# A change to a kernel

A Trainium2 kernel in raw Bass. Each change is traced through the code before it is run; then its result is given, and at the end why.

## The inputs

From the reference program:

~~~python
D_MODEL = 1024
BATCH = 1
SEQ = 256
DEPTH = 1
CHUNK = 64
NORM_EPS = 1e-5
SB_HEADS = 8
SB_HEAD_DIM = 64
SB_WIDTH = SB_HEADS * SB_HEAD_DIM
Q_BLOCK = 128
POOL_WINDOWS = (2, 4, 8, 16)
POOL_GROUPS = len(POOL_WINDOWS)
POOL_GROUP_DIM = 128
POOL_WIDTH = POOL_GROUPS * POOL_GROUP_DIM
MIX_WIDTH = SB_WIDTH + POOL_WIDTH
IN_PROJ_WIDTH = 3 * SB_WIDTH + POOL_WIDTH
N_EXPERTS = 32
TOP_K = 4
D_FF = D_MODEL
SWIGLU_LIMIT = 7.0
SWIGLU_ALPHA = 1.702
EXPERT_BLOCK = 256
kernel_name = "stickbreak_pool_hybrid_moe"
_drawn_inputs = setup_inputs
def setup_inputs(seed: int = 0) -> dict:
    key = jax.random.key(seed)
    ks = jax.random.split(key, 17)
    f32 = jnp.float32
    nrm = lambda k, shape, s: jax.random.normal(k, shape, f32) * s
    L = DEPTH
    return {
        "x": jax.random.normal(ks[0], (BATCH, SEQ, D_MODEL), f32),
        "norm1_g": 1.0 + nrm(ks[1], (L, D_MODEL), 0.02),
        "w_in": nrm(ks[2], (L, D_MODEL, IN_PROJ_WIDTH), D_MODEL ** -0.5),
        "sb_norm_g": 1.0 + nrm(ks[3], (L, SB_WIDTH), 0.02),
        "w_pool": nrm(ks[4], (L, POOL_GROUPS, POOL_GROUP_DIM, POOL_GROUP_DIM), POOL_GROUP_DIM ** -0.5),
        "pool_scale": 1.0 + nrm(ks[5], (L, POOL_GROUPS, POOL_GROUP_DIM), 0.02),
        "w_out": nrm(ks[6], (L, MIX_WIDTH, D_MODEL), MIX_WIDTH ** -0.5),
        "norm2_g": 1.0 + nrm(ks[7], (L, D_MODEL), 0.02),
        "w_router": nrm(ks[8], (L, D_MODEL, N_EXPERTS), D_MODEL ** -0.5),
        "b_router": nrm(ks[9], (L, N_EXPERTS), 0.01),
        "w_gate_up": nrm(ks[10], (L, N_EXPERTS, D_MODEL, 2 * D_FF), D_MODEL ** -0.5),
        "b_gate_up": nrm(ks[11], (L, N_EXPERTS, 2 * D_FF), 0.02),
        "w_down": nrm(ks[12], (L, N_EXPERTS, D_FF, D_MODEL), D_FF ** -0.5),
        "b_down": nrm(ks[13], (L, N_EXPERTS, D_MODEL), 0.02),
        "final_norm_g": 1.0 + nrm(ks[14], (D_MODEL,), 0.02),
    }
def setup_inputs(seed=0):
    import zlib
    import numpy as np
    out = dict(_drawn_inputs(seed))
    spreads = {}
    factors = {'b_router': 2.869, 'b_gate_up': 6.653, 'b_down': 7.547, 'final_norm_g': 2.869}
    for name, (base, spread) in spreads.items():
        noise = np.random.default_rng([zlib.crc32(name.encode()), seed]).standard_normal(out[name].shape)
        drawn = base * np.exp(spread * noise) if base else spread * noise
        out[name] = __import__('jax').numpy.asarray(drawn.astype(out[name].dtype))
    for name, factor in factors.items():
        out[name] = (out[name] * factor).astype(out[name].dtype)
    return out
~~~

## The kernel

This version passes the check below. Parts that the changes do not touch are left out, as marked.

~~~python
from contextlib import ExitStack
import concourse.bass as bass
from concourse import mybir
F32 = mybir.dt.float32
I32 = mybir.dt.int32
BF16 = mybir.dt.bfloat16
ALU = mybir.AluOpType
ACT = mybir.ActivationFunctionType
AX_X = mybir.AxisListType.X
P = 128
EPS = 1e-5
TOP_K = 4
# ... lines 13 to 18 left out
def build(nc, x, norm1_g, w_in, sb_norm_g, w_pool, pool_scale, w_out, norm2_g, w_router, b_router,
          w_gate_up, b_gate_up, w_down, b_down, final_norm_g, out):
    _, S, D = x.shape
# ... lines 22 to 25 left out
    _, NG, GC, _ = w_pool.shape
    HD = 64
    TT = S // P
    KD = D // P
    KF = F // P
    NPAIR = SBW // P
    HALF = 512
    assert (S, D, F, NIN, NE, SBW, NG, GC) == (256, 1024, 1024, 2048, 32, 512, 4, 128)
    CHUNK = 2048
    RING = 16
    UP_CHUNKS = KD
    DOWN_CHUNKS = KF // 2
    PER_EXPERT = UP_CHUNKS + DOWN_CHUNKS
    BODY = 4
    PAIRS = 5
    FIRST = 2 + 2 * PAIRS
    NLOOP = (NE - FIRST) // BODY
    PER_PAIR, PER_BODY = 2 * PER_EXPERT, BODY * PER_EXPERT
    EXTRA = 6
    PLACES = RING + EXTRA
    FRONT, LATE = [12, 13, 14, 15, 0, 1], [RING + 4, RING + 5]
    BACK = [*range(2, 8), *range(RING, RING + 4), *range(8, 12)]
    ONCE, SIXTH, ONCE_PLACE = 7, 6, PLACES
# ... lines 49 to 55 stand in the diff
        if stage == "first":
            return FIRST_PLACES[n]
        if stage == "pair":
            return PAIR_PLACES[n // 2] + n % 2
        return ROUND[n // 2 % len(ROUND)] + n % 2
    SINGLE = range(20, 24)
    SINGLE_LOAD = 0
    FIRST_PAIR = [(r, c) for r in range(2) for c in range(UP_CHUNKS)]
    FIRST_PAIR += [(r, UP_CHUNKS + c) for r in range(2) for c in range(DOWN_CHUNKS)]
    def first_signals(pair, chunks=PER_PAIR):
        return sum(FIRST_PLACES[n] // 2 == pair for n in range(chunks)
                   if n not in (SIXTH, ONCE) and (n in SINGLE or n % 2 == 0))
    def pair_signals(pair, loads=LAST + 1):
        return sum(PAIR_PLACES[p] // 2 == pair for p in range(loads))
    def signals(pair):
        return (first_signals(pair) + PAIRS * pair_signals(pair)
                + (PAIR_PLACES[SINGLE_LOAD] // 2 == pair))
    def loads_of(n, stage):
        pair = slot_of(n, stage) // 2
        if stage == "first":
            return first_signals(pair, (n | 1) + 1)
# ... lines 77 to 85 stand in the diff
        "wgu": w_gate_up.rearrange("l e d f -> (l e d) f"),
        "wd": w_down.rearrange("l e f d -> (l e f) d"),
        "bgu": b_gate_up.rearrange("l e (r c) -> (l e) r c", c=HALF),
    }
    with ExitStack() as ctx:
        def sb(name, shape, dt=F32):
            return ctx.enter_context(nc.sbuf_tensor(name, shape, dt))
        def sem(name):
            return ctx.enter_context(nc.semaphore(name))
        ring = sb("ring", [P, RING * CHUNK])
        w_qk = ring[:, 0:4 * CHUNK].rearrange("p (k n) -> p k n", k=KD)
        w_v = ring[:, 4 * CHUNK:6 * CHUNK].rearrange("p (k n) -> p k n", k=KD)
        w_u = ring[:, 6 * CHUNK:8 * CHUNK].rearrange("p (k n) -> p k n", k=KD)
        w_o = ring[:, 8 * CHUNK:12 * CHUNK].rearrange("p (k n) -> p k n", k=KD)
        WO_ROWS = (4, 6, 0, 2)
        xres = sb("xres", [P, TT, D])
        late = sb("late", [P, 2 * CHUNK])
        xn = late[:, 0:CHUNK].rearrange("p (a b) -> p a b", a=TT)
# ... lines 104 to 106 left out
        fgrow = late[:, CHUNK:CHUNK + D]
# ... lines 108 to 110 left out
        def part(lo, n, a=None):
            v = area[:, lo:lo + n]
            return v if a is None else v.rearrange("p (a b) -> p a b", a=a)
        hT = part(0, KD * S, KD)
        mixT = [xn[:, 1, S * j:S * (j + 1)] for j in range(4)] + [part(S * j, S) for j in range(4)]
        qkT = part(2048, 2048, 8)
        vtok = part(4096, TT * SBW, TT)
        uT = part(5120, NG * (S + 16), NG)
        lw = [part(6208 + 768 * i, 768, 2) for i in range(2)]
        aw = [part(7744 + 768 * i, 768, 2) for i in range(2)]
        win = [part(9280 + 272 * i, 272) for i in range(2)]
        sq = part(9824, S)
        h2T = part(0, KD * S, KD)
        xT = part(0, 1024, KD)
# ... lines 125 to 131 stand in the diff
            c = HALF * (r ^ half)
            return wide[half * SLOTS:(half + 1) * SLOTS, c:c + HALF]
        hidT_all = wide[:].rearrange("p (a b) -> p a b", a=KF)
        wpool = sb("wpool", [P, NG, GC])
        hidT = wpool[:]
        small = wpool[:].rearrange("p g c -> p (g c)")
        def table(lo, n):
            return small[:, TT * lo:TT * (lo + n)].rearrange("p (a b) -> p a b", a=TT)
        lg, lgr = table(0, NE + 4), table(36, NE + 4)
        mask, ex, exm, top8 = table(72, NE), table(104, NE), table(136, NE), table(168, 8)
        wrouter = sb("wrouter", [P, KD, NE])
# ... lines 143 to 149 left out
        ident = sb("ident", [P, P])
        masks = sb("masks", [P, 4 * P])
        negtri, negones, before, headmean = [masks[:, P * i:P * (i + 1)] for i in range(4)]
# ... lines 153 to 160 left out
        gateT, bdown, fg = xT[:, 0:2, :], wrouter[:].rearrange("p k e -> p (k e)"), vecs[0:8, :]
        many = [part(0, 4 * S, 4), masks[:].rearrange("p (a b) -> p a b", a=2),
# ... lines 163 to 166 left out
        rank = sb("rank", [P, TT, NE + 2])
        gtab = sb("gtab", [P, TT, NE // 2 + 1, 3])
        stat = sb("stat", [P, 24])
        negtop, epsc, most, info = stat[:, 16:18], stat[:, 18:19], stat[0:1, 19:21], stat[:, 21:24]
        flag = sb("flag", [1, 2], I32)
        acc = ctx.enter_context(nc.psum_tensor("acc", [P, TT, D], F32))
        bank = [acc[:, b // 2, (b % 2) * HALF:(b % 2 + 1) * HALF] for b in range(4)]
        bank += [ctx.enter_context(nc.psum_tensor(f"bank{i}", [P, HALF], F32)) for i in range(4, 8)]
# ... lines 175 to 182 stand in the diff
        wpool_in, wrouter_in, brow_in, bdown_in, fg_in = map(
            sem, ("wpool_in", "wrouter_in", "brow_in", "bdown_in", "fg_in"))
        wqk_in = [sem(f"wqk_in{i}") for i in range(8)]
        wv_in, wu_in, wout_in = sem("wv_in"), sem("wu_in"), sem("wout_in")
        six_in, once_in, swap_in = map(sem, ("six_in", "once_in", "swap_in"))
        chunk_in = [sem(f"chunk_in{i}") for i in range(PLACES // 2)]
        pickr_ok, diag_ok, lg_s = map(sem, ("pickr_ok", "diag_ok", "lg_s"))
        bias_in = sem("bias_in")
        chunks_used = sem("chunks_used")
# ... lines 192 to 208 left out
        wo_ok, x2_ok = sem("wo_ok"), sem("x2_ok")
# ... lines 210 to 224 left out
        sum_ok, fsq, frt, finv, fmul, fin, fin_a = map(
            sem, ("sum_ok", "fsq", "frt", "finv", "fmul", "fin", "fin_a"))
        def once_half(gu):
            return wide[:] if gu == 0 else part(1024, 1024)
        def pair_place(slot):
            if slot >= RING + 4:
                return late[:]
# ... lines 232 to 237 stand in the diff
            if slot == ONCE_PLACE:
                return once_half(gu)[:, half * HALF:(half + 1) * HALF]
            lo = gu * F + half * HALF
            return place(slot)[:, lo:lo + HALF]
        def down_w(slot, s, half):
            lo = s * D + half * HALF
            return place(slot)[:, lo:lo + HALF]
        OUT_PARTS = [(0, 0, 0, HALF), (0, 1, HALF, HALF), (1, 2, 0, HALF), (1, 3, HALF, 2 * P),
                     (1, 7, HALF + 2 * P, 2 * P)]
        def head_rms(j):
# ... lines 248 to 255 stand in the diff
        block = ctx.enter_context(nc.Block())
        @block.sync
        def _(sp):
            for tt in range(TT):
                sp.dma_start(xres[:, tt, :], x[0, tt * P:(tt + 1) * P, :]).then_inc(x_in[tt], 16)
            for k in range(KD):
                sp.dma_start(w_qk[:, k, :], w_in[0, k * P:(k + 1) * P, 0:2 * SBW]).then_inc(
                    wqk_in[k], 16)
            for w, col, done in ((w_v, 2 * SBW, wv_in), (w_u, 3 * SBW, wu_in)):
                for c in range(2):
                    sp.dma_start(w[:, 4 * c:4 * c + 4, :],
                                 w_in[0, c * HALF:(c + 1) * HALF, col:col + SBW].rearrange(
                                     "(k p) n -> p k n", p=P)).then_inc(done, 16)
            for c in range(4):
                row = WO_ROWS[c] * P
                sp.dma_start(w_o[:, 2 * c:2 * c + 2, :],
                             w_out[0, row:row + 2 * P, :].rearrange("(s p) n -> p s n", s=2)
                             ).then_inc(wout_in, 16)
            def load_two(e, c, s):
                src = rows_of(e, c, 2)
                dst = pair_place(s).rearrange("p (s f) -> p s f", s=src.shape[1])
                sp.dma_start(dst, src).then_inc(chunk_in[s // 2], 16)
            def load_one(e, c, s, done=None):
                src = rows_of(e, c, 1)
                dst = place(s).rearrange("p (s f) -> p s f", s=src.shape[1])
                sp.dma_start(dst, src).then_inc(chunk_in[s // 2] if done is None else done, 16)
            def load_once(gu):
                sp.dma_start(once_half(gu).unsqueeze(1),
                             rows_of(*FIRST_PAIR[ONCE], 1)[:, :, gu * F:(gu + 1) * F]).then_inc(once_in, 16)
            def free_first(n):
                s = slot_of(n, "first")
                if 0 <= s < 4:
                    sp.wait_ge(qk_ok, 1)
                elif s == 4:
                    sp.wait_ge(v_ok, 1)
                elif s == 6:
                    sp.wait_ge(u_ok, 2)
                elif s == RING:
                    sp.wait_ge(z_ok, NPAIR)
                    sp.wait_ge(o_ok, NPAIR)
                    sp.wait_ge(pool_ok, 2)
                elif s == RING + 2:
                    sp.wait_ge(ms_ok, NPAIR)
                elif s in (8, 10):
                    sp.wait_ge(wo_half, 1 + (s - 8) // 2)
                elif s == 11:
                    sp.wait_ge(wo_ok, 4)
                elif s == RING + 4:
                    sp.wait_ge(ssq, 6)
            def chunk(n):
                return FIRST_PAIR[n]
            def load_pair(e, p):
                load_two(e + p // 6, p % 6 * 2, PAIR_PLACES[p])
            def first_loads():
                load_one(*chunk(SIXTH), RING + 5, six_in)
                for n in (0, 2, 4, *range(8, 20, 2)):
                    free_first(n)
                    load_two(*chunk(n), slot_of(n, "first"))
                load_once(0)
                for n in (20, 21, 22):
                    free_first(n)
                    load_one(*chunk(n), slot_of(n, "first"))
                sp.wait_ge(lg_ok, 2)
                load_once(1)
                for h in range(2):
                    sp.wait_ge(chunks_used, h + 1)
                    load_one(2, h, PAIR_PLACES[0] + h)
                for p in range(1, LAST):
                    sp.wait_ge(chunks_used, 1 + max(n for n in range(PER_PAIR)
                                                    if FIRST_PLACES[n] // 2 == PAIR_PLACES[p] // 2))
                    load_pair(2, p)
                    if p == 2:
                        sp.wait_ge(chunks_used, SIXTH + 1)
                        load_one(*chunk(23), RING + 5)
            def pair_loads(e):
                for p in range(LAST + 1):
                    sp.wait_ge(chunks_used, e * PER_EXPERT + (2 * p + 2))
                    if p == SHARED:
                        load_pair(e, LAST)
                    elif p == LAST:
# ... lines 336 to 353 stand in the diff
                pair_loads(i * 2 + 2)
            ring_loads()
            for r in range(1, BODY):
                load_expert(FIRST + r, r * PER_EXPERT, max(0, RING - PER_EXPERT) if r == 1 else 0)
            with sp.Fori(0, NLOOP - 2) as i:
                for r in range(BODY):
                    load_expert(i * BODY + (FIRST + BODY + r), r * PER_EXPERT)
            base = NE - BODY
            for r in range(2):
                load_expert(base + r, r * PER_EXPERT)
# ... lines 364 to 370 stand in the diff
                else:
                    for n in range(2):
                        sp.wait_ge(chunks_used, base + m + n + 1 - RING)
                        src = rows_of(NE - 1, c + n, 1)
                        dst = place(slot_of(m) + n).rearrange("p (s f) -> p s f", s=src.shape[1])
                        sp.dma_start(dst, src).then_inc(
                            last_in[(m - LAST_SINGLE) // 2] if n else chunk_in[slot_of(m) // 2], 16)
            sp.wait_ge(fin, 1)
            sp.dma_start(out[0, 0:P, :], xn[:, 0, :]).then_inc(out_done, 16)
            sp.wait_ge(fin, 2)
            sp.dma_start(out[0, P:2 * P, HALF:D], xn[:, 1, HALF:D]).then_inc(out_done, 16)
            sp.wait_ge(out_done, 48)
        @block.gpsimd
        def _(pool):
            g = nc.gpsimd
            g.memset(ident[:], 0.0).then_inc(pool_c, 1)
# ... lines 387 to 389 left out
            g.affine_select(ident[:], ident[:], compare_op=ALU.not_equal, fill=1.0, base=0,
                            pattern=[[-1, P]], channel_multiplier=1).then_inc(consts, 1)
            g.affine_select(negtri[:], negtri[:], compare_op=ALU.is_ge, fill=0.0, base=0,
                            pattern=[[-1, P]], channel_multiplier=1).then_inc(consts, 1)
            g.affine_select(before[:], before[:], compare_op=ALU.is_gt, fill=0.0, base=0,
                            pattern=[[1, P]], channel_multiplier=-1).then_inc(consts, 1)
            g.iota(iota[:], pattern=[[1, S]], base=0, channel_multiplier=0,
                   allow_small_or_imprecise_dtypes=True).then_inc(iota_f, 1)
            g.iota(row_of[:], pattern=[[-32, 2]], base=0, channel_multiplier=1,
                   allow_small_or_imprecise_dtypes=True).then_inc(row_c, 1)
            for tt in range(TT):
                g.iota(gtab[:, tt, :, 2], pattern=[[0, NE // 2 + 1]], base=tt * P,
# ... lines 402 to 408 left out
            for gr in range(NG):
                pool.wait_ge(u_c, gr // 2 + 1)
                src = uT[:, gr, :]
                for lev in range(gr + 1):
# ... lines 413 to 417 left out
                    dst = win[lev % 2]
                    g.tensor_tensor(dst[:, 16:16 + S], src[:, 16:16 + S], src[:, 16 - w:16 - w + S],
                                    ALU.add).then_inc(win_add, 1)
                    n += 1
                    src = dst
        @block.scalar
        def _(act):
            a = nc.scalar
            for i, (src, lo, n) in enumerate(((norm1_g, 0, 8), (sb_norm_g, 8, 4),
# ... lines 427 to 433 stand in the diff
            for tt in range(TT):
                act.wait_ge(tr, 2 * tt + 2)
                for k in range(4):
                    a.activation(hT[:, 4 + k, tt * P:(tt + 1) * P],
                                 bank[5 + 2 * tt][:, k * P:(k + 1) * P], ACT.Copy,
                                 scale=G1[:, 4 + k:5 + k]).then_inc(tr_a, 1)
            for tt in range(TT):
                a.activation(xn[:, tt, :], xres[:, tt, :], ACT.Square,
                             accum_out=stat[:, tt:tt + 1]).then_inc(ssq, 1)
                act.wait_ge(ssq, tt + 1)
# ... lines 444 to 451 stand in the diff
            def softplus_exp(j):
                t = lw[j % 2]
                act.wait_ge(z_ok, j + 1)
                if j >= 2:
                    act.wait_ge(zc_ok, j - 1)
                for h in range(2):
                    a.activation(t[:, h, :], bank[2 * (j % 2) + h][:, 0:384], ACT.Abs).then_inc(t1, 1)
# ... lines 459 to 512 left out
            for r in range(4):
                act.dma_start(bias[32 * r:32 * (r + 1), :], rows["bgu"][:, r, :]).then_inc(bias_in, 16)
            act.wait_ge(x2_ok, 2)
            a.activation(xn[:, 0, :], xres[:, 0, :], ACT.Square, accum_out=stat[:, 4:5]).then_inc(ssq, 1)
            act.wait_ge(ssq, 3)
            a.activation(stat[:, 6:7], stat[:, 4:5], ACT.Sqrt, scale=1.0 / D, bias=epsc[:]).then_inc(rtd, 1)
            act.wait_ge(x2_ok, 3)
# ... lines 520 to 522 left out
            a.activation(stat[:, 9:10], stat[:, 5:6], ACT.Copy, scale=1.0 / D, bias=EPS).then_inc(ssq, 1)
# ... lines 524 to 526 left out
            act.wait_ge(x2_ok, 5)
            a.activation(xn[:, 1, HALF:D], xres[:, 1, HALF:D], ACT.Square,
                         accum_out=stat[:, 8:9]).then_inc(ssq, 1)
            act.wait_ge(ssq, 6)
            a.activation(stat[:, 7:8], stat[:, 8:9], ACT.Sqrt, scale=1.0 / D,
# ... lines 532 to 550 left out
            def fast_hidden(e, dst=hidT):
                act.wait_ge(hT_ok, e + 1)
                a.activation(dst, BG[:].rearrange("p (j t) -> p j t", j=4), ACT.Copy).then_inc(hT_c, 1)
            def rows_out(used, r):
                act.wait_ge(chunks_used, used)
                lo = (r % 2) * SLOTS
                a.activation(ypair[lo:lo + SLOTS, 0:HALF], BY[0:SLOTS, :], ACT.Copy).then_inc(y_lo, 1)
            def fast_expert(e, r, gains=False):
# ... lines 559 to 562 left out
                rows_out((e + 1) * PER_EXPERT, r)
            with act.If(crowded):
# ... lines 565 to 575 left out
                def swap(n):
                    act.dma_start(place(RING + 4).rearrange("p (s f) -> p s f", s=1 if n == ONCE else 2),
                                  rows_of(*FIRST_PAIR[n], 1)).then_inc(swap_in, 16)
                act.wait_ge(chunk_in[(RING + 4) // 2], 16)
# ... lines 580 to 587 left out
            with act.Else():
# ... lines 589 to 593 left out
                rows_out(2 * UP_CHUNKS + DOWN_CHUNKS, 0)
                rows_out(2 * PER_EXPERT, 1)
# ... lines 596 to 606 left out
                act.wait_ge(chunks_used, NE * PER_EXPERT - DOWN_CHUNKS)
                a.activation(ylast(0, 0), BY[0:SLOTS, :], ACT.Copy).then_inc(y30, 1)
                act.wait_ge(chunks_used, NE * PER_EXPERT)
                a.activation(ylast(1, 0), BM[0:SLOTS, :], ACT.Copy).then_inc(y31, 1)
            for tt in range(TT):
# ... lines 612 to 617 left out
                a.activation(stat[:, 10 + tt:11 + tt], stat[:, 8 + tt:9 + tt], ACT.Sqrt,
                             scale=1.0 / D, bias=epsc[:]).then_inc(frt, 1)
# ... lines 620 to 625 left out
        def _(dve):
# ... lines 627 to 647 left out
            def choose_bias(e):
                return v.tensor_scalar(sel[:].rearrange("p (a b) -> p a b", a=2),
                                       row_of[:].unsqueeze(2).to_broadcast([P, 2, SLOTS]),
                                       iota[:, bass.ds(e, 1)], None, ALU.is_equal).then_inc(sel_ok, 1)
# ... lines 652 to 667 left out
            for tt in range(TT):
# ... lines 669 to 671 left out
                v.tensor_scalar(spread[tt], ident[:], stat[:, 2 + tt:3 + tt], -1.0, ALU.mult,
# ... lines 673 to 727 left out
            v.tensor_tensor(wrouter[:], wrouter[:], G2.unsqueeze(2).to_broadcast([P, KD, NE]),
# ... lines 729 to 731 left out
            v.reduce_sum(stack[:], ident[:].rearrange("p (a e) -> p e a", a=4), AX_X).then_inc(
# ... lines 733 to 760 left out
            def residual(n):
                tt, b, lo, w = OUT_PARTS[n]
                dve.wait_ge(wo_ok, max(1, n))
                v.tensor_tensor(xres[:, tt, lo:lo + w], xres[:, tt, lo:lo + w], bank[b][:, 0:w],
                                ALU.add).then_inc(x2_ok, 1)
# ... lines 766 to 815 left out
            def pick_rows(q, dst=pick):
                v.tensor_tensor(
                    dst.rearrange("p a (r s) -> p a r s", r=2),
                    iota[:, 1:SLOTS + 1].unsqueeze(1).unsqueeze(1).to_broadcast([P, TT, 2, SLOTS]),
                    rank[:, :, bass.ds(2 * q, 2)].unsqueeze(3).to_broadcast([P, TT, 2, SLOTS]),
# ... lines 821 to 846 left out
            def gathered(q, kh, ready, done, src=BM):
                dve.wait_ge(ready, q + 1)
                v.tensor_tensor(xT[:, 4 * kh:4 * kh + 4, :],
                                src[:].rearrange("p (k t) -> p k t", k=4),
# ... lines 851 to 864 left out
            def gathered_first(k, n, src, ready, nth, done):
                dve.wait_ge(ready, nth)
                lo = k % 4 * P
                v.tensor_tensor(xT[:, k:k + n, :],
                                src[:, lo:lo + n * P].rearrange("p (k t) -> p k t", k=n),
# ... lines 870 to 895 left out
            def swiglu(n, ready, gbank, ubank, gc, uc, sg, tm, hh, before_up=None):
                dve.wait_ge(ready[0], ready[1])
                v.tensor_scalar(gatec, gbank[:], LIMIT, None, ALU.min).then_inc(gc, 1)
                if before_up is not None:
# ... lines 900 to 915 left out
            def rows_out(e, r, used=None):
                dve.wait_ge(chunks_used, (e + 1) * PER_EXPERT if used is None else used)
                lo = (r % 2) * SLOTS
                v.tensor_copy(ypair[lo:lo + SLOTS, HALF:D], BY[SLOTS:P, :]).then_inc(y_hi, 1)
            def clamped(e, used):
                swiglu(e + 1, (chunks_used, used), BG, BU, gc_ok, uc_ok, sig_ok, t_ok, h_ok)
            def pair_before_last():
# ... lines 923 to 933 left out
                clamped(e, e * PER_EXPERT + UP_CHUNKS)
# ... lines 935 to 946 left out
                clamped(e, e * PER_EXPERT + UP_CHUNKS)
# ... lines 948 to 951 left out
            def last_pair():
                used = (NE - 2) * PER_EXPERT + UP_CHUNKS
                clamped(NE - 2, used)
                choose_bias(NE - 1)
                used += UP_CHUNKS
                clamped(NE - 1, used)
                dve.wait_ge(chunks_used, used + DOWN_CHUNKS)
                v.tensor_copy(ylast(0, 1), BY[SLOTS:P, :]).then_inc(y30, 1)
                dve.wait_ge(chunks_used, used + 2 * DOWN_CHUNKS)
                v.tensor_copy(ylast(1, 1), BM[SLOTS:P, :]).then_inc(y31, 1)
            def first_pair():
                pick_rows(1)
                swiglu(1, (chunks_used, UP_CHUNKS), BG, BU, gc_ok, uc_ok, sig_ok, t_ok, h_ok)
# ... lines 965 to 969 left out
                dve.wait_ge(chunks_used, UP_CHUNKS + 2)
                gate_rows()
                swiglu(2, (chunks_used, 2 * UP_CHUNKS), bank[0], bank[1], gc_ok, uc_ok, sig_ok, t_ok, h_ok)
                choose_bias(2)
                dve.wait_ge(bd_ok, 8)
                rows_out(0, 0, 2 * UP_CHUNKS + DOWN_CHUNKS)
# ... lines 976 to 979 left out
            def fast_pair(q):
                pick_rows(q + 1)
                swiglu(2 * q + 1, (chunks_used, q * (2 * PER_EXPERT) + UP_CHUNKS), BG, BU, gc_ok, uc_ok, sig_ok, t_ok, h_ok)
# ... lines 983 to 989 left out
                swiglu(2 * q + 2, (chunks_used, q * (2 * PER_EXPERT) + (PER_EXPERT + UP_CHUNKS)), BG, BU, gc_ok, uc_ok, sig_ok, t_ok, h_ok)
# ... lines 991 to 994 left out
            with dve.If(crowded):
                dve.wait_ge(once_in, 32)
                gate_rows()
                for tt in range(TT):
                    v.tensor_scalar(diag[tt], ident[:], stat[:, 6 + tt:7 + tt], None,
                                    ALU.mult).then_inc(diag_ok, 1)
                for tt in range(TT):
                    for dst, lo, n in ((many[0], 0, 4), (many[1], 4, 2), (many[2], 6, 2)):
                        kh, k = lo // 4, lo % 4
                        dve.wait_ge(tr, 10 + 2 * tt + kh)
                        v.tensor_tensor(
                            dst[:, :, tt * P:(tt + 1) * P],
# ... lines 1007 to 1010 left out
                for tt in range(TT):
                    for hf in range(2):
                        rows = xres[:, tt, hf * HALF:(hf + 1) * HALF]
                        v.tensor_tensor(rows, rows, bank[2 * tt + hf], ALU.add).then_inc(n_acc, 1)
                with dve.Fori(0, NE) as e:
                    for tt in range(TT):
# ... lines 1017 to 1024 left out
                        for hf in range(2):
                            v.scalar_tensor_tensor(
                                out=xres[:, tt, hf * HALF:(hf + 1) * HALF], in0=bank[5 + hf][:],
                                scalar=gate[:, tt, bass.ds(e, 1)],
# ... lines 1029 to 1054 left out
            v.scalar_tensor_tensor(out=xn[:, 1, HALF:D], in0=bank[3], scalar=stat[:, 11:12],
                                   in1=fgrow[:, HALF:D], op0=ALU.mult, op1=ALU.mult).then_inc(fin, 1)
        @block.tensor
        def _(pe):
# ... lines 1059 to 1062 left out
                for _ in range(n):
                    mm(bank[3][:], ones[:], ones[:].unsqueeze(1).to_broadcast([P, 4, P]), start=True)
            pe.wait_ge(ones_c, 1)
            keep_warm(8)
            pe.wait_ge(consts, 5)
            def turn_vecs():
                for i in range(3):
                    pe.wait_ge(vecs_in[i], 16)
# ... lines 1071 to 1078 stand in the diff
                    for k in range(4):
                        lo = (4 * kh + k) * P
                        m = t.transpose(bank[4 + 2 * tt + kh][:, k * P:(k + 1) * P],
                                        d_step(src[:, tt, :], 4 * kh + k) if stepped
                                        else src[:, tt, lo:lo + P], ident[:])
                    m.then_inc(tr, 1)
            def spread_roots():
                pe.wait_ge(spread_ok, 2)
# ... lines 1087 to 1227 left out
            def logit_steps():
                for k in range(KD):
                    if k % 4 == 0:
                        pe.wait_ge(tr_c, 1 + k // 4)
                    m = mm(bank[0][NE * (k % 4):NE * (k % 4 + 1), 0:P], wrouter[:, k, :],
                           h2T[:, k, 0:P], start=(k < 4), stop=(k >= 4))
                m.then_inc(lp_ok, 1)
            def logits(steps):
                for k in steps:
                    m = mm(bank[1][:, 0:P], h2T[:, k, P:2 * P],
                           wrouter[:, k, :].unsqueeze(1).to_broadcast([P, 4, NE]), start=(k == 0),
                           stop=(k == KD - 1))
                return m
            def turn_last(b, k, n):
                for i in range(n):
                    m = t.transpose(bank[b][:, i * P:(i + 1) * P], d_step(xres[:, 1, :], k + i), ident[:])
                m.then_inc(tr, 1)
            pe.wait_ge(x2_ok, 1)
            turn(xres, 0, (0,))
            pe.wait_ge(x2_ok, 2)
# ... lines 1248 to 1250 left out
            pe.wait_ge(wrouter_c, 3)
            logit_steps()
            output(3, 6, 1)
            output(3, 7, 1).then_inc(wo_ok, 1)
            pe.wait_ge(lp_c, 1)
            mm(bank[0][:, 2 * P:2 * P + NE], lparts, stack[:], start=True, stop=True).then_inc(lg_ok, 1)
            pe.wait_ge(x2_ok, 3)
            turn_last(6, 0, 4)
            output(4, 6, 1)
            output(4, 7, 1).then_inc(wo_ok, 1)
            pe.wait_ge(x2_ok, 4)
            turn_last(4, 4, 2)
            pe.wait_ge(tr_a, 9)
            logits((0, 1))
            pe.wait_ge(x2_ok, 5)
            turn_last(5, 6, 2)
            logits((2, 3))
            pe.wait_ge(tr_c, 3)
            logits((4, 5))
            pe.wait_ge(tr_c, 4)
            logits((6, 7)).then_inc(lg_ok, 1)
            def add_bias(b, lo):
                mm(b[:], sel[lo:lo + 64, :], bias[lo:lo + 64, :], start=True)
            pe.wait_ge(bias_in, 64)
            pe.wait_ge(sel_ok, 1)
            add_bias(BG, 0)
# ... lines 1277 to 1282 left out
            def slot_info(q, rows01=pick):
                for tt in range(TT):
                    m = mm(BM[:, 0:3], rows01[:, tt, :], gtab[:, tt, bass.ds(q, 1), :].rearrange(
                        "p a b -> p (a b)"), start=(tt == 0), stop=(tt == 1))
                m.then_inc(info_ok, 1)
            def gather(q, kh, free, done):
                pe.wait_ge(pickr_ok, q + 1)
                if free is not None:
# ... lines 1291 to 1297 left out
            def gather_first(lo, n, dst, done, used=0):
                for k in range(lo, lo + n):
                    for tt in range(TT):
                        m = mm(dst[:, k % 4 * P:(k % 4 + 1) * P], d_step(xres[:, tt, :], k),
                               pick[:, tt, :], start=(k == lo and tt == 0),
                               stop=(k == lo + n - 1 and tt == 1))
                        if used and k == lo and tt == 0:
                            m.then_inc(chunks_used, used)
# ... lines 1306 to 1310 left out
            def add_b_down():
                pe.wait_ge(bdown_in, 64)
                for n, (tt, r) in enumerate(((0, 0), (0, 2), (1, 1), (1, 3), (1, 0), (1, 2), (0, 1), (0, 3))):
                    rows = slice(32 * r, 32 * (r + 1))
                    if n == 4:
                        pe.wait_ge(bd_ok, 4)
                    mm(acc[:, tt, 2 * P * r:2 * P * (r + 1)], gateT[rows, tt, :], bdown[rows, :],
                       start=(n < 4)).then_inc(bd_ok, 1)
            def chunk_wait(i, m, stage):
                slot = slot_of(m, stage)
                if stage == "first" and m == SIXTH:
                    pe.wait_ge(six_in, 16)
                elif stage == "first" and m == ONCE:
# ... lines 1324 to 1344 stand in the diff
                pe.wait_ge(scat_ok, q + 1)
                pe.wait_ge(y_lo, 2 * q + 2)
                pe.wait_ge(y_hi, 2 * q + 2)
                for tt in range(TT):
                    for hf in range(2):
                        m = mm(bank[2 * tt + hf][:], scat[:, tt * P:(tt + 1) * P],
                               ypair[:, hf * HALF:(hf + 1) * HALF])
                m.then_inc(comb_ok, 1)
            EARLY = 1
            def up_step(i, n, stage, k, cols, banks=(BG, BU)):
                slot = chunk_wait(i, n, stage)
                for gu, b in enumerate(banks):
                    for hf in range(2):
                        m = mm(b[hf * SLOTS:(hf + 1) * SLOTS, :], xT[:, k, cols],
                               up_w(slot, gu, hf), stop=(k == KD - 1))
# ... lines 1360 to 1363 left out
            def turn_gates():
                pe.wait_ge(gate_ok, 2)
                for tt in range(TT):
                    for r in range(4):
                        m = mm(bank[3][32 * r:32 * (r + 1), tt * P:(tt + 1) * P], gate[:, tt, :], ident[:],
# ... lines 1369 to 1372 left out
            def turn_hidden(e):
                pe.wait_ge(h_ok, e + 1)
                for j in range(4):
                    m = t.transpose(BG[:, j * P:(j + 1) * P], upc[:, j::4], ident[:])
                m.then_inc(hT_ok, 1)
            def first_pair():
# ... lines 1379 to 1381 left out
                for k in range(EARLY, KD):
# ... lines 1383 to 1391 left out
                    up_step(0, k, "first", k, first[0]).then_inc(chunks_used, 1)
# ... lines 1393 to 1395 left out
                for k in range(KD):
# ... lines 1397 to 1405 left out
                    up_step(0, UP_CHUNKS + k, "first", k, first[1], bank[0:2]).then_inc(chunks_used, 1)
                pe.wait_ge(hT_c, 1)
                for c in range(DOWN_CHUNKS):
                    if c == 2:
                        turn_hidden(1)
                    down_step(c, chunk_wait(0, 2 * UP_CHUNKS + c, "first"))
# ... lines 1412 to 1418 left out
                for c in range(DOWN_CHUNKS):
                    if c == 2:
                        gather(1, 1, xa_ok, gb_ok)
                    down_step(c, chunk_wait(0, 2 * UP_CHUNKS + DOWN_CHUNKS + c, "first"), hid1)
            def down_step(c, slot, src=hidT, dst=BY):
                for s in range(2):
                    f = 2 * c + s
                    half, j = f // 4, f % 4
                    for hf in range(2):
                        m = mm(dst[hf * SLOTS:(hf + 1) * SLOTS, :],
                               src[:, j, half * SLOTS:(half + 1) * SLOTS], down_w(slot, s, hf),
                               start=(f == 0), stop=(f == KF - 1))
                m.then_inc(chunks_used, 1)
            def final_gain():
                pe.wait_ge(fg_in, 16)
                for c in range(2):
                    for r in range(4):
                        m = mm((BY, BU)[c][:, r * P:(r + 1) * P],
                               ident[0:8, 4 * c + r:4 * c + r + 1].to_broadcast([8, P]), fg,
# ... lines 1438 to 1455 left out
            def last_pair():
                e = NE - 2
                def up(r):
                    for k in range(KD):
                        slot = last_slot(r, k)
                        for gu, b in ((0, BG), (1, BU)):
                            for hf in range(2):
                                m = mm(b[hf * SLOTS:(hf + 1) * SLOTS, :],
                                       xT[:, k, r * SLOTS:(r + 1) * SLOTS], up_w(slot, gu, hf),
                                       stop=(k == KD - 1))
                        m.then_inc(chunks_used, 1)
# ... lines 1467 to 1479 left out
                for c in range(DOWN_CHUNKS):
                    if c == 2:
                        turn_hidden(e + 1)
                    down_step(c, last_slot(0, UP_CHUNKS + c))
                pe.wait_ge(info_c, NE // 2)
                pe.wait_ge(hT_c, e + 2)
                for c in range(DOWN_CHUNKS):
                    if c == 2:
                        combine_one(0, (0,))
                    down_step(c, last_slot(1, UP_CHUNKS + c), hid31, BM)
                combine_one(0, (1,))
                combine_one(1)
            def fast_expert(i, r, q, stage, last=False):
                e = q * 2 + r % 2
                m0 = r * PER_EXPERT
                cols = slice((r % 2) * SLOTS, (r % 2 + 1) * SLOTS)
                halves = stage == "pair" and r == 0
# ... lines 1497 to 1501 left out
                elif r % 2 == 0:
                    pe.wait_ge(xb_ok, q + 1)
                for k in range(KD):
                    if halves and k == 4:
                        pe.wait_ge(xb_ok, q + 1)
                    up_step(i, m0 + k, stage, k, cols).then_inc(chunks_used, 1)
# ... lines 1508 to 1526 left out
                for c in range(DOWN_CHUNKS):
                    down_step(c, chunk_wait(i, m0 + UP_CHUNKS + c, stage))
            def fast_body(i, experts=BODY, last=False):
                for r in range(experts):
                    fast_expert(i, r, i * 2 + (FIRST // 2 + r // 2), "ring", last)
            with pe.If(roomy):
                first_pair()
                with pe.Fori(0, PAIRS) as i:
                    for r in range(2):
                        fast_expert(i, r, i + 1, "pair")
                with pe.Fori(0, NLOOP - 1) as i:
                    fast_body(i)
                fast_body(NLOOP - 1, 2, True)
                last_pair()
            with pe.Else():
# ... lines 1542 to 1554 left out
                def all_tokens(i, r, stage, last=False):
                    e = {"first": r, "pair": i * 2 + (2 + r), "ring": i * BODY + (FIRST + r)}[stage]
                    m0 = r * PER_EXPERT
                    def at(c):
                        if stage == "first":
                            n = FIRST_PAIR.index((r, c))
                            if n == ONCE:
                                pe.wait_ge(swap_in, 16)
                                return RING + 4
                            slot = chunk_wait(i, n, stage)
                            if n == 22:
                                pe.wait_ge(swap_in, 32)
                            return slot
                        return last_slot(r - 2, c) if last else chunk_wait(i, m0 + c, stage)
                    used = (0, UP_CHUNKS)[r] if stage == "first" else PER_EXPERT
                    pe.wait_ge(sel_ok, e + 1)
                    for tt in range(TT):
                        for b in range(4):
# ... lines 1573 to 1576 left out
                            if used and tt == 0 and b == 0:
                                m.then_inc(chunks_used, used)
                        for k in range(KD):
                            slot = at(k)
                            for b in range(4):
                                m = mm(bank[b][:], many[max(0, k // 2 - 1)][:, k if k < 4 else k % 2,
                                                                            tt * P:(tt + 1) * P],
                                       up_w(slot, b // 2, b % 2), stop=(k == KD - 1))
                        m.then_inc(n_up, 1)
                        for hf in range(2):
# ... lines 1587 to 1590 left out
                            for j in range(4):
                                m = t.transpose(BG[:, j * P:(j + 1) * P], upc[:, j::4], ident[:])
# ... lines 1593 to 1595 left out
                        for f in range(KF):
                            slot = at(UP_CHUNKS + f // 2)
                            for hf in range(2):
                                m = mm(bank[5 + hf][:], hidT_all[:, f, :], down_w(slot, f % 2, hf),
                                       start=(f == 0), stop=(f == KF - 1))
                                if stage == "first" and r == 1 and tt == 1 and f == 0 and hf == 0:
                                    m.then_inc(chunks_used, PER_EXPERT - UP_CHUNKS)
# ... lines 1603 to 1605 left out
                with pe.Fori(0, PAIRS) as i:
                    for r in range(2):
                        all_tokens(i, r, "pair")
                with pe.Fori(0, NLOOP - 1) as i:
                    for r in range(BODY):
                        all_tokens(i, r, "ring")
                for r in range(BODY):
                    all_tokens(NLOOP - 1, r, "ring", r >= 2)
                pe.wait_ge(n_acc, 4 * NE + 4)
                final_gain()
_INS = ["x", "norm1_g", "w_in", "sb_norm_g", "w_pool", "pool_scale", "w_out", "norm2_g", "w_router",
# ... lines 1617 to 1634 left out
~~~

## The check

Each version is built for the chip and then run in the instruction-level simulator with its race detector on. The run must end, and the outputs must be finite and agree with the reference within bounds. A version can fail by a data race, a semaphore race, a deadlock, NaN or inf, wrong values, a read of memory that it has not written, or a refusal by the build. The simulator fills memory that was never written with NaN and refuses most reads of bytes that still belong to an earlier tile. The race detector takes semaphore waits and drains, with what follows from them, as order. Queue order serves between TensorE's matmuls and transposes, except in the row-tile case below; on another engine it does not order a compute instruction's write after an earlier compute instruction's read, whatever the distance. It also counts as data races, when nothing orders them, two engines on one PSUM bank and 32-partition quadrant, reads included; two matmuls from different row tiles of one tiling mode into one bank and quadrant; and two Pool instructions in which different Q7 cores both read or both write the same 16 partitions, the cores being counted from each operand's start partition. A wait on an engine's compute instruction covers its earlier compute instructions. Most reads of SBUF or PSUM bytes last written under another tensor's name are refused, padding included.

## Change 1, to the kernel above

~~~diff
--- before.py
+++ after.py
@@ -49,7 +49,9 @@
     FIRST_PLACES = FRONT + [RING + 5, ONCE_PLACE] + BACK + LATE
     SHARED, LAST = 5, 11
     PAIR_PLACES = (FRONT + BACK + LATE)[0::2] + [(FRONT + BACK)[2 * SHARED]]
-    ROUND = [PAIR_PLACES[p] for p in (0, 1, 2, 3, 4, 8, 9, LAST)]
+    ROUND_OF = (0, 1, 2, 3, 8, 9, 4, LAST)
+    ROUND = [PAIR_PLACES[p] for p in ROUND_OF]
+    QUAD = 4
     assert len(FIRST_PLACES) == PER_PAIR and sorted(ROUND) == list(range(0, RING, 2))
     assert PER_BODY % RING == 0 and UP_CHUNKS == 8 and DOWN_CHUNKS == 4 and (NE - FIRST) % BODY == 0
     def slot_of(n, stage="ring"):
@@ -77,9 +79,18 @@
         if stage == "pair":
             return (first_signals(pair) + pair_signals(pair, n // 2 + 1)
                     + (PAIR_PLACES[SINGLE_LOAD] // 2 == pair))
-        return signals(pair) + n // RING + 1
-    LAST_LOADS = [(0, c, 24 + c) for c in range(0, 8, 2)]
-    LAST_LOADS += [(1, c, 32 + c if c < 4 else None) for c in range(0, 8, 2)]
+        return signals(pair) + sum(ring_signal(m) == pair for m in range(0, n + 1, 2))
+    def ring_signal(m):
+        slot = slot_of(m)
+        c = m % PER_EXPERT
+        if c < UP_CHUNKS:
+            return slot // QUAD * 2 if c % QUAD == 0 else None
+        return slot // 2
+    def ring_signals(pair):
+        return sum(ring_signal(m) == pair for m in range(0, PER_BODY, 2))
+    def ring_pair(m):
+        return slot_of(m) // QUAD * 2 if m % PER_EXPERT < UP_CHUNKS else slot_of(m) // 2
+    LAST_LOADS = [(0, c, 24 + c) for c in (0, QUAD)] + [(1, 0, 32), (1, QUAD, None)]
     LAST_LOADS += [(r, 8 + c, 36 + 4 * r + c) for r in range(2) for c in (0, 2)]
     LAST_SINGLE = 40
     rows = {
@@ -125,7 +136,7 @@
         gatec, upc = [part(1024 + HALF * i, HALF) for i in range(2)]
         hid1 = xT[:, 4:8, :]
         diag = [gatec[:, tt * P:(tt + 1) * P] for tt in range(TT)]
-        g2rows = part(7744, 2 * P)[0:4, :]
+        g2rows = part(7744, 4 * P)[0:2, :]
         wide = sb("wide", [P, D])
         ypair = wide[:]
         def ylast(r, half):
@@ -175,8 +186,8 @@
         G1, SBG, PSC = vecT[:, 0:8], vecT[:, 8:12], vecT[:, 12:16]
         G2 = vecT[:, 16:24]
         def d_step(src, k):
-            lo = (k // 2) * 2 * P
-            return src[:, lo + k % 2:lo + 2 * P:2]
+            lo = (k // 4) * 4 * P
+            return src[:, lo + k % 4:lo + 4 * P:4]
         BG, BU, BY, BM = bank[4], bank[5], bank[6], bank[7]
         x_in = [sem(f"x_in{i}") for i in range(TT)]
         vecs_in = [sem(f"vecs_in{i}") for i in range(4)]
@@ -232,6 +243,10 @@
             if slot >= RING:
                 return part((slot - RING + 1) * CHUNK, 2 * CHUNK)
             return ring[:, slot * CHUNK:(slot + 2) * CHUNK]
+        def quad_place(slot):
+            if slot >= RING:
+                return part(CHUNK, QUAD * CHUNK)
+            return ring[:, slot * CHUNK:(slot + QUAD) * CHUNK]
         def place(slot):
             return pair_place(slot & ~1)[:, (slot % 2) * CHUNK:(slot % 2 + 1) * CHUNK]
         def up_w(slot, gu, half):
@@ -248,8 +263,8 @@
             return xn[:, 0, S * j:S * (j + 1)]
         def rows_of(e, c, n):
             if c < UP_CHUNKS:
-                src = rows["wgu"][bass.ds(e * D + (c // 2) * 2 * P, 2 * P), :]
-                return src.rearrange("(p s) f -> p s f", s=2)[:, c % 2:c % 2 + n, :]
+                src = rows["wgu"][bass.ds(e * D + (c // 4) * 4 * P, 4 * P), :]
+                return src.rearrange("(p s) f -> p s f", s=4)[:, c % 4:c % 4 + n, :]
             c -= UP_CHUNKS
             src = rows["wd"][bass.ds(e * F + (c // 2) * 4 * P, 4 * P), :]
             return src.rearrange("(p s) f -> p s f", s=4)[:, 2 * (c % 2):2 * (c % 2) + 2 * n, :]
@@ -336,18 +351,27 @@
                         load_pair(e + 2, SHARED)
                     else:
                         load_pair(e + 2, p)
+            def load_four(e, c, s):
+                dst = quad_place(s).rearrange("p (s f) -> p s f", s=QUAD)
+                sp.dma_start(dst, rows_of(e, c, QUAD)).then_inc(chunk_in[s // 2], 16)
             def ring_loads():
                 e = FIRST - 2
-                for j, place_of in enumerate(ROUND):
-                    p = LAST if j == len(ROUND) - 1 else PAIR_PLACES.index(place_of)
-                    if p > SHARED and j == SHARED:
+                for j, p in enumerate(ROUND_OF):
+                    if j == SHARED:
                         sp.wait_ge(chunks_used, e * PER_EXPERT + 2 * SHARED + 2)
                         load_pair(e, LAST)
                     sp.wait_ge(chunks_used, e * PER_EXPERT + 2 * p + 2)
-                    load_two(FIRST + j // 6, j % 6 * 2, place_of)
+                    r, c = FIRST + j // 6, j % 6 * 2
+                    if c >= UP_CHUNKS:
+                        load_two(r, c, ROUND[j])
+                    elif c % QUAD:
+                        load_four(r, c - 2, ROUND[j - 1])
             def load_expert(e, m0, begun=0):
-                for c in range(begun, PER_EXPERT, 2):
-                    sp.wait_ge(chunks_used, e * PER_EXPERT + (c + 1) - (RING - 1))
+                for c in range(begun, UP_CHUNKS, QUAD):
+                    sp.wait_ge(chunks_used, e * PER_EXPERT + (c + QUAD) - RING)
+                    load_four(e, c, slot_of(m0 + c))
+                for c in range(UP_CHUNKS, PER_EXPERT, 2):
+                    sp.wait_ge(chunks_used, e * PER_EXPERT + (c + 2) - RING)
                     load_two(e, c, slot_of(m0 + c))
             first_loads()
             with sp.Fori(0, PAIRS - 1) as i:
@@ -364,7 +388,10 @@
             base *= PER_EXPERT
             for r, c, m in LAST_LOADS:
                 if m is None:
-                    load_two(base // PER_EXPERT + 2 + r, c, RING + c - 4)
+                    load_four(base // PER_EXPERT + 2 + r, c, RING)
+                elif c < UP_CHUNKS:
+                    sp.wait_ge(chunks_used, base + m + QUAD - RING)
+                    load_four(base // PER_EXPERT + 2 + r, c, slot_of(m))
                 elif m < LAST_SINGLE:
                     sp.wait_ge(chunks_used, base + m + 2 - RING)
                     load_two(base // PER_EXPERT + 2 + r, c, slot_of(m))
@@ -427,7 +454,7 @@
                                               (pool_scale, 12, 4))):
                 v = src[0, :, :] if len(src.shape) == 3 else src.rearrange("l (r c) -> (l r) c", c=P)
                 act.dma_start(vecs[lo:lo + n, :], v).then_inc(vecs_in[i], 16)
-            act.dma_start(g2rows, norm2_g.rearrange("l (r c) -> (l r) c", c=2 * P)).then_inc(vecs_in[3], 16)
+            act.dma_start(g2rows, norm2_g.rearrange("l (r c) -> (l r) c", c=4 * P)).then_inc(vecs_in[3], 16)
             act.wait_ge(edge_c, 3)
             a.activation(stat[:, 15:16], epsc[:], ACT.Sqrt).then_inc(warm, 1)
             act.wait_ge(vec_c, 1)
@@ -444,8 +471,8 @@
                 a.activation(stat[:, 2 + tt:3 + tt], stat[:, tt:tt + 1], ACT.Sqrt, scale=1.0 / D,
                              bias=epsc[:]).then_inc(rtd, 1)
             act.dma_start(wpool[:], w_pool[0].rearrange("g c d -> c g d")).then_inc(wpool_in, 16)
-            act.dma_start(wrouter[:].rearrange("p (c s) e -> p c s e", s=2), w_router[0].rearrange(
-                "(c p s) e -> p c s e", p=P, s=2)).then_inc(
+            act.dma_start(wrouter[:].rearrange("p (c s) e -> p c s e", s=4), w_router[0].rearrange(
+                "(c p s) e -> p c s e", p=P, s=4)).then_inc(
                 wrouter_in, 16)
             act.dma_start(brow[:], b_router.broadcast_to([P, NE])).then_inc(brow_in, 16)
             act.dma_start(fg, final_norm_g.rearrange("(r c) -> r c", c=P)).then_inc(fg_in, 16)
@@ -1071,8 +1098,8 @@
                 t.transpose(bank[0][:, 0:16], vecs[:], ident[0:16, 0:16]).then_inc(vec_t, 1)
             def turn_g2():
                 pe.wait_ge(vecs_in[3], 16)
-                for s in range(2):
-                    m = t.transpose(bank[4][:, s:8:2], g2rows[:, s::2], ident[0:4, 0:4])
+                for s in range(4):
+                    m = t.transpose(bank[4][:, s:8:4], g2rows[:, s::4], ident[0:2, 0:2])
                 m.then_inc(vec_t, 1)
             def turn(src, tt, halves=(0, 1), stepped=True):
                 for kh in halves:
@@ -1324,21 +1351,31 @@
                     pe.wait_ge(once_in, 32)
                 elif stage == "first":
                     pe.wait_ge(chunk_in[slot // 2], 16 * loads_of(m, stage))
+                elif stage == "pair":
+                    pe.wait_ge(chunk_in[slot // 2],
+                               i * (16 * pair_signals(slot // 2)) + 16 * loads_of(m, stage))
                 else:
-                    between = 16 * (pair_signals(slot // 2) if stage == "pair" else PER_BODY // RING)
-                    pe.wait_ge(chunk_in[slot // 2], i * between + 16 * loads_of(m, stage))
+                    pair = ring_pair(m)
+                    pe.wait_ge(chunk_in[pair], i * (16 * ring_signals(pair)) + 16 * loads_of(m, stage))
                 return slot
-            ring_at = {(r, c + n): m if m is None else m + n for r, c, m in LAST_LOADS for n in range(2)}
+            ring_at = {(r, c + n): m if m is None else m + n for r, c, m in LAST_LOADS
+                       for n in range(QUAD if c < UP_CHUNKS else 2)}
+            def last_signals(pair, m):
+                sent = [ring_pair(n) for n in range(0, 24, 2) if ring_signal(n) is not None]
+                sent += [slot_of(n) // 2 for r, c, n in LAST_LOADS if n is not None and n <= m]
+                return signals(pair) + (NLOOP - 1) * ring_signals(pair) + sent.count(pair)
             def last_slot(r, c):
                 m = ring_at[r, c]
                 if m is None:
-                    pair = (RING + c - 4) // 2
+                    pair = RING // 2
                     pe.wait_ge(chunk_in[pair], 16 * (signals(pair) + 1))
-                    return RING + c - 4
+                    return RING + c - QUAD
                 if m > LAST_SINGLE and m % 2:
                     pe.wait_ge(last_in[(m - LAST_SINGLE) // 2], 16)
                     return slot_of(m)
-                return chunk_wait(NLOOP - 1, m, "ring")
+                pair = slot_of(m) // 2 if c >= UP_CHUNKS else slot_of(m) // QUAD * 2
+                pe.wait_ge(chunk_in[pair], 16 * last_signals(pair, m))
+                return slot_of(m)
             def combine(q, wait_x2=False):
                 if wait_x2:
                     pe.wait_ge(pre_ok, 4)
~~~

### Trace

1. Hunks in order.
 - 49: `ROUND_OF` reorders ring places; `QUAD = 4`.
 - 77: `loads_of` ring return, new `ring_signal`, `ring_signals`, `ring_pair`; `LAST_LOADS` in fours.
 - 125: `g2rows` becomes [2, 512] at 7744.
 - 175: `d_step` takes step 4 inside 512 columns.
 - 232: `quad_place`, four chunks.
 - 248: `rows_of` up rows grouped by four per partition.
 - 336: `load_four`, `ring_loads`, `load_expert`.
 - 364: last loads by four.
 - 427, 444: DMA layouts of norm2_g and w_router.
 - 1071: `turn_g2` makes four transposes into `bank[4]`.
 - 1324: `chunk_wait`, `ring_at`, `last_signals`, `last_slot`.

2. Places. FIRST_PLACES is 12,13,14,15,0,1,21,22,2..7,16..19,8..11,20,21. PAIR_PLACES is 12,14,0,2,4,6,16,18,8,10,20,6. New ROUND is 12,14,0,2,8,10,4,6; its sorted form is 0,2,..,14, so the assert holds. Ring chunk m, by eight pairs: m 0-3 at 12-15, 4-7 at 0-3, 8-11 at 8-11, 12-15 at 4-7, then again. Every up group of the ring begins at m a multiple of 4, so each quad is contiguous and aligned. This closes.

3. Row permutation. Up chunk c now holds rows `(c//4)*512 + 4p + c%4`. `d_step(src, k)` selects `(k//4)*512 + k%4 :: 4`, the same rows. w_router is loaded with `(c p s)`, s=4, so k = 4c+s holds the same rows. For G2, `bank[4][:, s:8:4]` receives columns s and s+4 from `g2rows[:, s::4]`, two rows by 128: column 4c+s gets row c, element 4p+s. The output is [128, 2] and the identity [2, 2], which match. `load_two` and `load_one` use c%4 + n at most 4. All agree.

4. `g2rows` space. It now spans 7744 to 8256 on two partitions, inside the range of `aw[0]` (7744 to 8512), and the old one also began there. Is it read before `aw` is written? The transpose issue point and the `aw` writes are in lines left out; the start address is the old one and the extra columns stay within the same `aw[0]`. No failure is shown.

5. `quad_place(16)` is `part(2048, 8192)`, ending at 10240, the same end as the old pair 18 (6144 + 4096). Places 16 to 19 map to `place` through `pair_place`: 16 at 2048, 18 at 6144. They match. `load_four` has dst [P, 4, 2048] and src [P, 4, 2048]; legal, and its partition dim comes first.

6. Freeing in the loads. `ring_loads`: j=1 loads quad 12 after waits for p=0 and 1; j=3 quad 0; j=4, 5 are c=8, 10 of expert 12, `load_two` at 8 and 10; j=5 also sends LAST first; j=6 waits p=4; j=7 waits p=11 and calls `load_four(FIRST+1, 0, ROUND[6]=4)`. LAST is at place 6 and is the 12th chunk pair, so its wait covers it. `load_expert(e, m0)` waits `e*12 + c + 4 - 16`: a group is overwritten once the four chunks 16 earlier are used. For r=1 begun=4, matching m=12..15 already loaded. Freeing is sound.

7. Which semaphore signals. `load_four` increments `chunk_in[s // 2]`: slot 12 to 6, 0 to 0, 8 to 4, 4 to 2. `ring_signal` gives `slot // 4 * 2`, the same. Down chunks use slot//2. Counts per body: chunk_in[2] gets m=12, 28 and 44; chunk_in[3] gets m=46 only.

8. Which counts the PE waits for. The ring branch of `chunk_wait`:
`pair = ring_pair(m)`
`pe.wait_ge(chunk_in[pair], i * (16 * ring_signals(pair)) + 16 * loads_of(m, stage))`
`ring_pair` names the quad's base. But `loads_of` still begins with `pair = slot_of(n, stage) // 2`, unchanged, and then returns `signals(pair) + sum(ring_signal(m) == pair ...)`. For the third and fourth chunk of a quad this is the odd pair, not the one waited on. Does the mixed count exceed what the base semaphore holds?

9. `signals` values. first_signals: 1 for pairs 0 to 4, 6, 7; pair 3 gets n=12 only, so 1; pair 5 gets n=20 and 21, so 2. pair_signals: 1 each, but 2 for pair 3, because PAIR_PLACES holds 6 twice. SINGLE_LOAD adds 1 to pair 6. With PAIRS = 5: pair 0: 6; 1: 6; 2: 6; 3: 1 + 10 = 11; 4: 6; 5: 7; 6: 7; 7: 6.

10. First trip, i = 0.
 - m=0, slot 12: waits chunk_in[6] for 7+1 = 8, i.e. 128. Sent: 7 and one. Passes.
 - m=2, slot 14: pair 7 gives 6 + 0 = 6, waits chunk_in[6] at 96. Weaker, but m=0 already waited on the same DMA. Harmless.
 - m=4: chunk_in[0] at 7. m=6, slot 2: pair 1 gives 6, on chunk_in[0]. Harmless.
 - m=8 and m=10, down: chunk_in[4] at 7 and chunk_in[5] at 8; each sent. Passes.
 - m=12, slot 4: chunk_in[2] at 6+1 = 7. Sent 7. Passes.
 - m=14, slot 6, `14 % 12 = 2 < 8`, so ring_pair = 2; `loads_of` takes pair 3: 11 + 0 = 11. The wait is chunk_in[2] >= 176.

11. Can chunk_in[2] reach 176? It holds 6 loads from the first and pair stages (place 4: one first load, five pair loads) and one from m=12: 112. The next increment is m=28, `load_expert(FIRST + 2, 24)` at c=4, which waits `chunks_used >= (FIRST+2)*12 + 8 - 16`, i.e. ring chunk 16 complete, so m=14 and 15 used. Those are used only by the PE after the wait at 176. The PE waits for SP and SP for the PE. Every other increment on chunk_in[2] comes later on the SP queue, behind that wait. The cycle closes.

12. Does another path escape? The path under `pe.If(roomy)` runs `fast_body(i)`, whose `up_step` calls `chunk_wait` for every k; expert 1 of the body reaches m=14. The other path's `at(c)` returns `chunk_wait(i, m0 + c, stage)` in ring stage, with the same count. Both meet it at i = 0.

13. Remaining places. `last_slot` computes its pair and `last_signals(pair, m)` consistently and does not use `loads_of`, so it is unaffected. `(1, 4, None)` loads slot 16 and signals chunk_in[8], waited at `signals(8) + 1`; consistent. Had m=14 passed, m=26 (slot 10) would ask chunk_in[4] for signals(5) plus one m=10 load, 8, against 6 plus m=8 and m=24, also 8; harmless at i = 0.

14. Weighing. The layout changes, places and freeing are consistent. The single certain fault is the ring wait at m=14 (expert 13), asking chunk_in[2] for 176 when only 112 can arrive before the PE proceeds. It needs no special schedule and occurs before the kernel's ring part ends; the printed earlier stages show no data race or build refusal. The forecast is a deadlock.

Verdict before the run: it deadlocks (chance of passing: 3 in 100).

### Result

The version failed with a data race.

~~~text
RaceCondition: Single-core race (core 0)
WRITE(xres) without proper synchronization with prior op READ(xres) which is PE instruction #269, but this WRITE is only synchronized with PE instructions through #268.
Prior Instruction I-1767 :  PE Matmult wait:S[x2_ok]>=4 out=[dt.float32@bank4_set:[[512, 128], [1, 128]]] in=[dt.float32@ident_set:[[128, 128], [1, 128]], dt.float32@xres_set+1536:[[2048, 128], [4, 128]]] start_tensor_calc=True stop_tensor_calc=True is_transpose=True tile_size=(128, 128) tile_position=(0, 0) 
Current Instruction I-1018 : DVE TensorTensor wait:S[wo_ok]>=4 out=[dt.float32@xres_set+1792:[[2048, 128], [1, 256]]] in=[dt.float32@xres_set+1792:[[2048, 128], [1, 256]], dt.float32@bank7_set:[[512, 128], [1, 256]]] op=AluOpType.add  update:S[x2_ok]++1
~~~

## Trying a fix

The change's `d_step` makes k = 4 read columns 512, 516, ... 1020 of token tile 1: the prior transpose's `xres_set+1536`, step 4. Previously k = 4, 5 stopped at column 767, so `x2_ok` at 4 sufficed before `turn_last(4, 4, 2)`. Part 4 of `OUT_PARTS`, offset 1792, width 256, is added by the current DVE instruction after `wo_ok` reaches 4. That covers PE #268, not transpose #269, which may also read old columns. A repair must hold both transposes until that fifth `x2_ok`; moving the wait keeps the new layout. The deadlock of trace steps 8 to 11 also remains: at m = 14 `loads_of` counts pair 3 (11) for `chunk_in[2]`, which holds 7. It should count `ring_pair(n)`.

~~~diff
--- before.py
+++ after.py
@@ -80,4 +80,5 @@
             return (first_signals(pair) + pair_signals(pair, n // 2 + 1)
                     + (PAIR_PLACES[SINGLE_LOAD] // 2 == pair))
+        pair = ring_pair(n)
         return signals(pair) + sum(ring_signal(m) == pair for m in range(0, n + 1, 2))
     def ring_signal(m):
@@ -1286,9 +1287,8 @@
             output(4, 6, 1)
             output(4, 7, 1).then_inc(wo_ok, 1)
-            pe.wait_ge(x2_ok, 4)
+            pe.wait_ge(x2_ok, 5)
             turn_last(4, 4, 2)
             pe.wait_ge(tr_a, 9)
             logits((0, 1))
-            pe.wait_ge(x2_ok, 5)
             turn_last(5, 6, 2)
             logits((2, 3))
~~~

The fifth `x2_ok` follows every residual write, so transposes k = 4 to 7 read finished columns. The message shows the DVE reaching that write with nothing required beyond PE #268, so the stronger wait should close no cycle. With `ring_pair(n)`, m = 14 asks `chunk_in[2]` for 6 + 1 = 7 loads, which arrive; m = 26 asks pair 4 for 8. The remaining risk is a hidden overlap, likely around `g2rows` or the last loads. Chance of passing: 85 in 100.

The patched version passed the check.

The run confirms the two mends together; neither was run alone, so the `ring_pair(n)` line is supported by its count, not by a test of its own, and the patched version was not run on a chip. The patch cures both faults. It gives up the overlap of the fifth residual part with `logits((0, 1))`, which does not need that part; placing `turn_last(4, 4, 2)` after those logits, behind the existing wait at 5, should keep it. That order also needs `tr_a` to reach 9 without these two transposes, which lines left out decide.

## Why change 1 failed

The rule for the race: every part that the read touches must be ordered before it, by a wait that counts the part's write or by other order that follows from the waits. Here `x2_ok` is the only printed order between the residual parts and these transposes.

The rule for the second fault: a threshold must be one that the semaphore waited on can reach before the waiting engine has to go on, and it must cover the load needed unless an earlier wait does. Counting and waiting on one pair gives both here; a lower count from another pair, as at m = 2, was harmless only because the wait at m = 0 had covered the same DMA.

A chip's results could be wrong from the race too: engines run in parallel and synchronize only through semaphores, as the Trainium skill's page "Trainium Architecture — The Big Picture" says.

The trace in hindsight. Step 3 left the race out. What it says of the permutation ("the same rows", "All agree") is true, but it did not ask whether the waits of the callers of `d_step` still cover the wider span. Listing `turn_last` beside `OUT_PARTS` would have shown it: k = 0 to 3 need part 2 and wait for 3, while k = 4 and 5 now need parts 3 and 4 and waited only for 4. In step 14 the omission became two false statements: "the printed earlier stages show no data race", and "The single certain fault".

The deadlock of steps 8 to 11 recounts and was in the failing version, but the race, earlier in the kernel, ended the run first. The trace had a real fault but ranked it as the first and only one.

To carry over. When a change alters the stride or span of a shared slicing helper, list every caller and compare the columns it now reads with the parts its semaphore wait covers, besides checking that the permutation is consistent.
